# A change to a kernel

A Trainium2 kernel in raw Bass. Each change is traced through the code before it is run; then its result is given, and at the end why.

## The inputs

From the reference program:

~~~python
D_MODEL = 1024
BATCH = 1
SEQ = 1024
DEPTH = 1
GRID_W = 64
CTX_LEN = 256
HEAD_DIM = 64
A_HEADS = 8
A_KV_HEADS = 2
A_WINDOW = 128
A_BLOCK = 128
B_HEADS = 8
NA_MAX_KH = 8
NA_KW = 16
NA_ROW_BLOCK = 2
A_WIDTH = A_HEADS * HEAD_DIM
A_KV_WIDTH = A_KV_HEADS * HEAD_DIM
B_WIDTH = B_HEADS * HEAD_DIM
MIX_WIDTH = A_WIDTH + B_WIDTH
IN_COLS = A_WIDTH + 2 * A_KV_WIDTH + 3 * B_WIDTH
FFN_HIDDEN = -(-8 * D_MODEL // (3 * 256)) * 256
N_MOD = 6
ROPE_BASE = 10000.0
EPS = 1e-6
CHUNK = 64
D_MIX = D_MODEL
D_A = D_MIX // 2
D_B = D_MIX - D_A
A_HEADS_2 = 4
A_HEAD_DIM = D_A // A_HEADS_2
B_HEADS_2 = 4
B_DK = D_B // 2
B_DV = D_B
B_HEAD_K = B_DK // B_HEADS_2
B_HEAD_V = B_DV // B_HEADS_2
B_GATE_RANK = 16
B_GATE_TAU = 16.0
D_FF = 4 * D_MODEL
D_IN = 2 * D_A + 2 * B_DK + 2 * B_DV + B_GATE_RANK
_drawn_inputs = setup_inputs
def setup_inputs(seed=0):
    out = dict(first_inputs(seed))
    for name, value in second_inputs(seed + 1).items():
        if name != "x":
            out[name + "_2"] = value
    return out
def setup_inputs(seed=0):
    import zlib
    import numpy as np
    out = dict(_drawn_inputs(seed))
    spreads = {}
    factors = {'norm1_g': 4.218,
     'qn_a': 8.0,
     'kn_a': 8.0,
     'sink_a': 8.0,
     'qn_b': 8.0,
     'kn_b': 8.0,
     'rpb_b': 8.0,
     'on_a': 3.521,
     'on_b': 3.519,
     'norm2_g': 2.826,
     'gmlp_ln_g_2': 19.262,
     'gmlp_ln_b_2': 45.446,
     'gla_out_g_2': 10.122,
     'gmlp_bs_2': 8.0,
     'gmlp_out_g_2': 6.361,
     'post_mix_g_2': 2.957,
     'pre_ff_g_2': 2.773,
     'post_ff_g_2': 3.1}
    for name, (base, spread) in spreads.items():
        noise = np.random.default_rng([zlib.crc32(name.encode()), seed]).standard_normal(out[name].shape)
        drawn = base * np.exp(spread * noise) if base else spread * noise
        out[name] = __import__('jax').numpy.asarray(drawn.astype(out[name].dtype))
    for name, factor in factors.items():
        out[name] = (out[name] * factor).astype(out[name].dtype)
    return out
~~~

## The kernel

This version passes the check below. Parts that the changes do not touch are left out, as marked.

~~~python
from contextlib import ExitStack
import numpy as np
import concourse.bass as bass
from concourse import mybir
F32 = mybir.dt.float32
F32R = mybir.dt.float32r
ALU = mybir.AluOpType
ACT = mybir.ActivationFunctionType
AX_X = mybir.AxisListType.X
ds = bass.ds
P = 128
D = 1024
S = 1024
# ... lines 14 to 42 left out
def program(nc, t, out):
# ... lines 44 to 136 left out
    with ctx:
        ps = ctx.enter_context(nc.psum_tensor("ps", [P, 8, 512], F32))
# ... lines 139 to 166 left out
        kb_tr, kb_hi, kb_lo = early("kb_tr"), early("kb_hi"), early("kb_lo")
# ... lines 168 to 260 left out
        def norm_tile(pool, j, before, width, groups=1):
# ... lines 262 to 287 left out
        def turn_tile(pe, j, b, before, bank0=4, step=2):
# ... lines 289 to 297 left out
        def turned_hi(act, j, b, before, bank0=4, at=0, step=2):
# ... lines 299 to 301 left out
        def turned_lo(dve, j, b, before, bank0=4, at=0, step=2):
            dve.wait_ge(th_done, before - T_O + j + 1)
            dve.tensor_tensor(tile_cols(ht_lo, j + at), turned(b, bank0, step), tile_cols(ht_hi, j + at).bitcast(F32), ALU.subtract).then_inc(tl_done, 1)
        def norms_pool(pool, n, before, width, groups=1):
# ... lines 306 to 705 left out
        def ctx_keys_lo(dve, b):
            dve.wait_ge(kb_hi, b + 1)
            dve.tensor_tensor(ctx_rows(b, 1), ctx_keys(b), ctx_rows(b, 0).bitcast(F32), ALU.subtract).then_inc(kb_lo, 1)
        A, B = 0, 1
        NB = NT
        def unit(ph, i, n):
            return 32 * ph + NB * i + n
# ... lines 713 to 748 left out
        def keys_through(u):
            return NC + sum(key_side(x) for x in range(u + 1))
# ... lines 751 to 756 left out
        def side_free(pe, u):
            pe.wait_ge(tail_evac, tails_through(u - 1))
            pe.wait_ge(ql_done, queries_through(u - 1))
            pe.wait_ge(kb_lo, keys_through(u - 1))
        def sides_turned(act, u):
            act.wait_ge(qt_done, queries_through(u))
            act.wait_ge(kb_tr, keys_through(u))
# ... lines 764 to 784 left out
        def keys_lo(dve, u):
            dve.wait_ge(kb_hi, keys_through(u))
            for x in range(2):
                done_lo = dve.tensor_tensor(key_rows(u, 1)[:, x], turned_keys()[:, x], key_rows(u, 0)[:, x].bitcast(F32), ALU.subtract)
            done_lo.then_inc(kb_lo, 1)
# ... lines 790 to 792 left out
            pe.wait_ge(dense_evac, D_O)
        def keys_act(act):
            act.wait_ge(*panel_used(P_O - 1))
            first_queries_hi(act)
            wide_evict(act, 3, X_TILES[3][-1])
            for b in range(NC):
                ctx_keys_hi(act, b)
        def keys_dve(dve):
            first_queries_lo(dve)
            ctx_keys_lo(dve, 0)
        def pool_x(pool):
            for r, (_, tiles, heads) in enumerate(X_ROOTS):
                pool_roots(pool, r)
                for x in heads:
                    pool_gains(pool, X_HEADS[x], tiles, 0, x)
        def pool_norms(pool):
            for j in range(6):
                norm_tile(pool, j, T_X, D)
            pool.wait_ge(xn_done, 4)
            for j in (4, 5):
                root_tile(pool, j, T_X, q_nat[:, j, :])
            for j in (6, 7):
                norm_tile(pool, j, T_X, D)
            for j in (6, 7):
                root_tile(pool, j, T_X, q_nat[:, j, :])
            for j in range(NC):
                norm_tile(pool, j, T_C, D)
            for j in range(NC):
                root_tile(pool, j, T_C, ctx_in[:, j, :])
        def pair_cols(ph, i, n):
            return q_nat[:, n, AW * ph + P * i:AW * ph + P * i + P]
        def first_queries():
            return ps[:, 6, :], [q_t[:, 0, part, :] for part in range(2)]
        def turn_first_queries(pe):
            pe.wait_ge(roped, ROPED)
            pe.wait_ge(hg_done, 5)
            for b in range(4):
                mm = pe.transpose(ps[:, 6, b * P:(b + 1) * P], pair_cols(A, 0, b), ident[:, :])
            mm.then_inc(qt_done, 1)
        def first_queries_hi(act):
            source, (hi, _) = first_queries()
            act.wait_ge(qt_done, 1)
            act.activation(hi, source, ACT.Copy).then_inc(qh_done, 1)
        def first_queries_lo(dve):
            source, (hi, lo) = first_queries()
            dve.wait_ge(qh_done, 1)
            dve.tensor_tensor(lo, source, hi.bitcast(F32), ALU.subtract).then_inc(ql_done, 1)
        def turn_queries(pe, half, ph, i, n):
            for b in range(2):
                mm = pe.transpose(side_bank(half)[:, b * P:(b + 1) * P], pair_cols(ph, i, n + b), ident[:, :])
            mm.then_inc(qt_done, 1)
        def query_rows(half, ph, i, n, part):
            if ph == A:
                return side_bank(half), q_t[:, n // 4, part, (n % 4) * P:(n % 4 + 2) * P]
            return side_bank(half).rearrange("p (r c) -> p r c", c=GRID), by_columns(qb_t[i % 2][part][:, :], 2 * n, 4)
        def queries_hi(act, u, half, ph, i, n):
            sides_turned(act, u)
            if ph == A:
                if i:
                    act.wait_ge(s_done, unit(ph, i, n) - NB + 2)
            elif i:
                act.wait_ge(s_done, 32 + NB * (i - 1))
            source, rows = query_rows(half, ph, i, n, 0)
            act.activation(rows, source, ACT.Copy).then_inc(qh_done, 1)
        def queries_lo(dve, half, ph, i, n):
            dve.wait_ge(qh_done, QUERY_GROUPS.index((ph, i, n)) + 1)
            source, low = query_rows(half, ph, i, n, 1)
            _, high = query_rows(half, ph, i, n, 0)
            dve.tensor_tensor(low, source, high.bitcast(F32), ALU.subtract).then_inc(ql_done, 1)
        def queries_of(ph, i, n, part, j):
            rows = slice(HD * j, HD * j + HD)
            if ph == A:
                return q_t[rows, n // 4, part, (n % 4) * P:(n % 4 + 1) * P]
            return qb_t[i % 2][part][rows, n * P:(n + 1) * P]
        def pe_scores(pe, ph, i, n):
            u = unit(ph, i, n)
            first, width = local(n)
            pe.wait_ge(ql_done, query_turn(ph, i, n) + 1)
            if u == 0:
                pe.wait_ge(ka_lo, 3)
# ... lines 873 to 879 stand in the diff
                        mm = pe.matmul(ps[:, 2 * j + bank, at0:at0 + w], queries_of(ph, i, n, x, j),
                                       kt[HD * j:HD * j + HD, 4 if ph == A else i, y, a:a + w], start=(m == 0), stop=(m == 2))
            mm.then_inc(s_done, 1)
        def pe_turn_p(pe, ph, i, n, j):
            u = unit(ph, i, n)
            pe.wait_ge(exp_done, 2 * u + j + 1)
            if u == 0 and j == 0:
                pe.wait_ge(kb_lo, 1)
            if u:
                pe.wait_ge((pa_evac, pb_evac)[j], u)
            for c in range(4):
                mm = pe.transpose(ps[:, 4 + 2 * j, c * P:(c + 1) * P], probs[:, j, c * P:(c + 1) * P], ident[:, :])
            if has_tail(n):
                if j == 0:
                    side_free(pe, u)
                mm = pe.transpose(ps[:, 5, j * P:(j + 1) * P], probs[:, j, 4 * P:5 * P], ident[:, :])
            mm.then_inc(pt_done, 1)
        def pe_sides(pe, u):
            if not has_tail(u % NB) and (key_side(u) or query_sides(u)):
                side_free(pe, u)
            if key_side(u):
                turn_keys(pe, u)
            for half, target in query_sides(u):
                turn_queries(pe, half, *target)
        def act_sides(act, u):
            if key_side(u):
                keys_hi(act, u)
            for half, target in query_sides(u):
                queries_hi(act, u, half, *target)
        def dve_sides(dve, u):
            if key_side(u) and query_sides(u):
                dve.wait_ge(qh_done, queries_through(u))
            if key_side(u):
                keys_lo(dve, u)
            for half, target in query_sides(u):
                queries_lo(dve, half, *target)
        def pe_values(pe, ph, i, n):
            u = unit(ph, i, n)
            pe.wait_ge(pa_evac, u + 1)
            pe.wait_ge(pb_evac, u + 1)
            if has_tail(n):
                pe.wait_ge(tail_evac, tails_through(u))
            if u:
                pe.wait_ge(on_evac, u)
            else:
                pe.wait_ge(kb_lo, NC)
            if u == NB * PAIRS:
                pe.wait_ge(v_in, 16 * COLS)
            every = chunks(n)
            for c, tile in enumerate(every):
                for j in range(2):
                    col = HD * j if ph == A else P * i + HD * j
                    mm = pe.matmul(ps[HD * j:HD * j + HD, 7, 0:P], (v_a if ph == A else v_b)[:, tile, col:col + HD],
                                   prob_t[n % 2][:, j, c * P:(c + 1) * P], start=(c == 0), stop=(c == len(every) - 1))
            mm.then_inc(pv_done, 1)
        def pe_turn_o(pe, ph, i, n):
            pe.wait_ge(ot_evac, unit(ph, i, n) + 1)
            pe.transpose(ps[:, 7, P:2 * P], o_t[:, :], ident[:, :]).then_inc(on_done, 1)
        def each_unit():
            for ph in (A, B):
                for i in range(PAIRS):
                    for n in range(NB):
                        yield ph, i, n
        LAST = (B, PAIRS - 1, NB - 1)
        def attention_pe(pe):
            pe_scores(pe, A, 0, 0)
            for ph, i, n in each_unit():
                ahead, behind = following(ph, i, n), preceding(ph, i, n)
                if ahead:
                    pe_scores(pe, *ahead)
# ... lines 950 to 960 stand in the diff
            u = unit(ph, i, n)
            _, width = local(n)
            act.wait_ge(min_done, 2 * u + j + 1)
            if u:
                act.wait_ge(pt_done, 2 * u - 1 + j)
            low = small[:, j, 2:3]
            first = 7 if ph == A else 8
            act.activation(probs_s[:, j, first:8 + CTX + width], masked_s[:, j, first:8 + CTX + width], ACT.Exp, bias=low,
                           scale=-1.0, accum_out=den[:, n % 2, j, 0:1]).then_inc(exp_done, 1)
        def act_tail(act, ph, i, n):
            u = unit(ph, i, n)
            act.wait_ge(pt_done, 2 * u + 2)
            sides_turned(act, u)
            act.activation(prob_t[n % 2][:, :, 4 * P:5 * P], ps[:, 5, 0:2 * P].rearrange("p (j n) -> p j n", n=P), ACT.Copy).then_inc(tail_evac, 1)
        def act_p(act, ph, i, n):
            u = unit(ph, i, n)
            act.wait_ge(pt_done, 2 * u + 1)
            if u > 1:
                act.wait_ge(pv_done, u - 1)
            act.activation(prob_t[n % 2][:, 0, 0:4 * P], ps[:, 4, :], ACT.Copy).then_inc(pa_evac, 1)
        def act_o(act, ph, i, n):
            u = unit(ph, i, n)
            act.wait_ge(pv_done, u + 1)
            if u:
                act.wait_ge(on_done, u)
            act.activation(o_t[:, :], ps[:, 7, 0:P], ACT.Copy).then_inc(ot_evac, 1)
        QUARTER_AT = [unit(B, 2, 3), unit(B, 2, 5), unit(B, 2, 7), unit(B, 3, 0)]
        def attention_act(act):
            act_exp(act, A, 0, 0, 0)
            act_exp(act, A, 0, 0, 1)
            for ph, i, n in each_unit():
                u = unit(ph, i, n)
                ahead, behind = following(ph, i, n), preceding(ph, i, n)
                if behind:
                    act_o(act, *behind)
                act_p(act, ph, i, n)
                if has_tail(n):
                    act_tail(act, ph, i, n)
                act_sides(act, u)
                for j in range(2):
                    if ahead:
                        act_exp(act, *ahead, j)
                if ph == B and i < 2 and n % 2:
                    sum_a(act, 4 * i + n // 2)
                if u in QUARTER_AT:
                    quarter_act(act, QUARTER_AT.index(u))
                if ph == B and i == PAIRS - 1 and n >= 2:
                    sum_b(act, n - 2)
        def dve_min(dve, ph, i, n, j):
            u = unit(ph, i, n)
            first, width = local(n)
            dve.wait_ge(s_done, u + 1)
            if u:
                dve.wait_ge(exp_done, 2 * u - 1 + j)
            if ph == A and n == 0:
                head = i + 4 * j
                dve.tensor_copy(small[:, j, 3:4], neg_sink[:, head:head + 1])
                dve.tensor_copy(masked_s[:, j, 7:8], neg_sink[:, head:head + 1])
                dve.drain()
            scores = ps[:, 2 * j:2 * j + 2, :].rearrange("p a n -> p (a n)")[:, CTX:2 * CTX + width]
            out = masked[:, j, 0:CTX + width]
            start = small[:, j, 3:4] if ph == A else BIG
            if ph == A:
                dve.wait_ge(band_in, 16)
                at0 = 5 * P if n == 0 else 0
                table = band[:, :, :].rearrange("p a n -> p (a n)")[:, at0:at0 + CTX + width]
            else:
                dve.wait_ge(tab_done, 4 * i + (4 if has_tail(n) else 2))
                table = inner[:, j, :] if has_tail(n) else edge[i % 2][:, j, 0:CTX + width]
            if ph == B and n == 0:
                row = edge[i % 2][:, j, :]
                table = bass.AP(row.tensor, row.offset, [list(row.ap[0]), [CTX + P, 2], [1, CTX]])
                out, scores = (x.rearrange("p (a n) -> p a n", a=2) for x in (out, scores))
            dve.tensor_tensor_reduce(out, scores, table, 1.0, start, ALU.add, ALU.min, small[:, j, 2:3]).then_inc(min_done, 1)
        def dve_p(dve, ph, i, n):
            u = unit(ph, i, n)
            dve.wait_ge(pt_done, 2 * u + 2)
            if u > 1:
                dve.wait_ge(pv_done, u - 1)
            dve.tensor_copy(prob_t[n % 2][:, 1, 0:4 * P], ps[:, 6, :]).then_inc(pb_evac, 1)
        def dve_sums(dve, ph, i, n):
            u = unit(ph, i, n)
# ... lines 1043 to 1048 left out
        def dve_on(dve, ph, i, n):
            u = unit(ph, i, n)
# ... lines 1051 to 1054 left out
        def attention_dve(dve):
# ... lines 1056 to 1058 left out
            for ph, i, n in each_unit():
                u = unit(ph, i, n)
# ... lines 1061 to 1082 left out
        def table_inner(pool, i, j):
            pool.wait_ge(tab_done, 4 * i + 2)
            if i and j == 0:
                pool.wait_ge(min_done, 2 * unit(B, i - 1, NB - 2) + 2)
# ... lines 1087 to 1105 left out
        def sync_attention(sp):
# ... lines 1107 to 1130 left out
            sp.wait_ge(s_done, unit(B, PAIRS - 1, 0))
# ... lines 1132 to 1175 left out
        def sum_b(act, n):
            act.wait_ge(on_evac, unit(B, PAIRS - 1, n) + 1)
# ... lines 1178 to 1273 left out
        def first_out_tile(pe, i):
# ... lines 1275 to 1277 left out
            elif i == 1:
                pe.wait_ge(tail_evac, tails_through(63))
                pe.wait_ge(ql_done, queries_through(63))
                pe.wait_ge(kb_lo, keys_through(63))
# ... lines 1282 to 3296 left out
~~~

## The check

Each version is built for the chip and then run in the instruction-level simulator with its race detector on. The run must end, and the outputs must be finite and agree with the reference within bounds. A version can fail by a data race, a semaphore race, a deadlock, NaN or inf, wrong values, a read of memory that it has not written, or a refusal by the build. The simulator fills memory that was never written with NaN and refuses most reads of bytes that still belong to an earlier tile. The race detector takes semaphore waits and drains, with what follows from them, as order. Queue order serves between TensorE's matmuls and transposes, except in the row-tile case below; on another engine it does not order a compute instruction's write after an earlier compute instruction's read, whatever the distance. It also counts as data races, when nothing orders them, two engines on one PSUM bank and 32-partition quadrant, reads included; two matmuls from different row tiles of one tiling mode into one bank and quadrant; and two Pool instructions in which different Q7 cores both read or both write the same 16 partitions, the cores being counted from each operand's start partition. A wait on an engine's compute instruction covers its earlier compute instructions. Most reads of SBUF or PSUM bytes last written under another tensor's name are refused, padding included.

## Change 1, to the kernel above

~~~diff
--- before.py
+++ after.py
@@ -873,7 +873,7 @@
             else:
                 pe.wait_ge(min_done, 2 * u)
             if u in (32, 33):
-                pe.wait_ge(kb_lo, keys_through(u - 3))
+                pe.wait_ge(kb_lo, keys_through(29 if u == 32 else 31))
             for bank, at0, a, w in [(0, CTX, S, CTX), (1, 0, first * P, width)]:
                 for m, (x, y) in enumerate(((0, 0), (0, 1), (1, 0))):
                     for j in range(2):
@@ -950,11 +950,11 @@
                 else:
                     turn_a(pe, 0)
                     turn_a(pe, 1)
+                pe_sides(pe, unit(ph, i, n))
                 if behind:
                     pe_values(pe, *behind)
                 pe_turn_p(pe, ph, i, n, 0)
                 pe_turn_p(pe, ph, i, n, 1)
-                pe_sides(pe, unit(ph, i, n))
                 if behind:
                     pe_turn_o(pe, *behind)
         def act_exp(act, ph, i, n, j):
~~~

### Trace

1. Hunks in order.
 - Hunk 1, `pe_scores`: for u = 32 the `kb_lo` threshold stays `keys_through(29)`. For u = 33 it goes from `keys_through(30)` to `keys_through(31)`.
 - Hunk 2, `attention_pe`: `pe_sides(u)` moves from after both `pe_turn_p` calls to before `pe_values` and `pe_turn_p`. It touches the side bank, bank 5's tail columns, `qt_done`, `kb_tr`, and the waits on `tail_evac`, `ql_done` and `kb_lo`.

2. Hunk 1: can u = 33 wait for something PE has not yet fed? `pe_scores` for 33 is issued in iteration 32, before `pe_sides(32)`. Keys through 31 were turned by `pe_sides(31)` in iteration 31. ACT reaches `keys_hi` for 31 after `act_p(31)` and any tail, whose transposes were also issued in iteration 31. The threshold is only stronger and its producer is already fed, so this closes.

3. Non-tail units. With `width` growing by a block for inner n and `prob_t` having a fifth chunk, the tail units appear to be n = 1..6 (`has_tail` itself is left out). At u = 0, `side_free` waits `kb_lo >= keys_through(-1) = NC`, now ahead of `pe_turn_p(0)`. Does that deadlock? `keys_dve` supplies only `ctx_keys_lo(dve, 0)`. The second call is in left-out lines, and whether `key_side(0)` or `query_sides(0)` holds is left out too. It stays open and is not used for the verdict. At u = 7 the waits name work of units up to 6, whose transposes are already issued; no cycle appears in the printed lines.

4. Tail units. `pe_sides` has `if not has_tail(u % NB) and (...): side_free(pe, u)`. At a tail unit it therefore waits for nothing itself. The waits were supplied by `if j == 0: side_free(pe, u)` inside `pe_turn_p(u, 0)`, which formerly ran first. Now `turn_keys`/`turn_queries` at a tail unit are issued before that `side_free`. The lost waits are `tail_evac >= tails_through(u-1)`, `ql_done >= queries_through(u-1)` and `kb_lo >= keys_through(u-1)`. Also moved behind the side writes are `exp_done >= 2u+1`, and `pa_evac` and `pb_evac` >= u.

5. Are sides ever turned at a tail unit? First queries cover n = 0..3 of pair (A,0). Group (A,0,4) is needed by scores of unit 4, issued in iteration 3. Group (A,0,6) is needed in iteration 5, and (A,1,0) by scores of unit 8 in iteration 7, before `pe_sides(7)`. All three must be turned in units 0..6. If there are two halves per unit (`side_bank` and `query_sides` are left out), unit 0 holds at most two, so at least one falls in the tail units 1..6. That `act_tail` calls `sides_turned(act, u)` before reading bank 5 agrees with sides at tail units.

6. Is there another order for such a unit, say u = 2? PE has just passed `pe_scores` of unit 3, waiting `min_done >= 6`. `dve_min` of unit 2 waits `s_done >= 3` and `exp_done >= 4`. Those exps of unit 1 were issued by ACT in iteration 0, before `act_p(1)` and `act_tail(1)`. `act_tail(1)` reads `ps[:, 5, 0:2 * P]` in ACT iteration 1. PE's last wait on ACT was `pe_turn_o(0)` on `ot_evac >= 1`, from `act_o` of unit 0, which precedes `act_p(1)`. So neither chain covers the unit 1 tail evacuation or a `queries_hi` of unit 1, if it has one.

7. Could DVE order supply it? If `dve_sides(1)` stood ahead of `dve_min` for unit 2, `min_done` would carry `qh_done` with it where unit 1 has query sides. The body of `attention_dve` is left out. Such cover would need sides in every preceding unit; a preceding tail without sides has only its ACT read, signalled by `tail_evac`, now waited too late.

8. What conflict results? `side_free` guards the side bank by `tail_evac` together with `ql_done` and `kb_lo`, which points to bank 5 shared with the tail. The Trainium skill's PSUM page says two engines on one bank and quadrant at once collide, disjoint columns and reads included. PE's side transpose for u overlaps the ACT evacuation or the DVE subtraction of u-1, and may overwrite the same side columns.

9. The later tail transposes of the same unit: `side_free` covers readers of u-1. ACT and DVE read the new sides only after `act_tail(u)` waits `pt_done >= 2u+2`, since `act_sides` follows it and the lo work waits on hi. That part closes.

10. Weighing: hunk 1 is harmless. The forecast is an unordered PSUM access on the side bank at an early tail unit, because `side_free` now follows the writes it guarded. A deadlock at unit 0 remains possible only through unseen lines.

Verdict before the run: it fails with a data race (chance of passing: 6 in 100).

### Result

The version failed with a data race.

~~~text
PsumBankConflict: PSUM bank conflict (core 0): PE WRITE(ps) and the earlier Activation READ(ps) both use PSUM bank 5, partitions 0-31, and nothing orders them: the earlier instruction is Activation instruction #162 and engine PE is only synchronized with Activation instructions through #160.
Prior Instruction I-5465 : ACT Activation wait:S[kb_tr]>=2 out=[dt.float32r@q_t_102_set+1024:[[2048, 128], [1, 256]]] in=[dt.float32@ps_set+2816:[[4096, 128], [1, 256]], 0, 1, 0] func=ActivationFunctionType.Copy  update:S[qh_done]++1
Current Instruction I-2056 :  PE Matmult out=[dt.float32@ps_set+2816:[[4096, 128], [1, 128]]] in=[dt.float32@ident_49_set:[[128, 128], [1, 128]], dt.float32@k_nat_78_set+128:[[6400, 128], [1, 128]]] start_tensor_calc=True stop_tensor_calc=True is_transpose=True tile_size=(128, 128) tile_position=(0, 0) 
~~~

## Trying a fix

Steps 4 and 8 found this: a tail unit's `pe_sides` waits for nothing. PE's `k_nat` transpose writes bank 5 at `ps+2816`, where Activation #162 (`queries_hi`) reads; PE is synchronized only through #160. The repair must put `side_free` before every side write.

~~~diff
--- before.py
+++ after.py
@@ -896,5 +896,5 @@
             mm.then_inc(pt_done, 1)
         def pe_sides(pe, u):
-            if not has_tail(u % NB) and (key_side(u) or query_sides(u)):
+            if key_side(u) or query_sides(u):
                 side_free(pe, u)
             if key_side(u):
~~~

Every side write now follows `side_free(u)`, which covers the previous units' tail copies and the subtractions that follow their ACT reads. The call in `pe_turn_p` remains for tail units without sides. From PE the named producers need only work issued in earlier iterations, so no cycle shows in printed lines. The unseen body of `attention_dve` could still place `dve_sides` behind something PE now issues later, a modest deadlock risk. Chance of passing: 88 in 100.

The patched version passed the check.

The passing run confirms that waiting in `pe_sides` at every unit that turns sides closes the race, and it showed no deadlock; the patched version was not run on a chip. The patch cures the fault and keeps both hunks. At tail units the side turns stay ahead of `pe_values` and `pe_turn_p`, now behind their own waits; `side_free` in `pe_turn_p` then repeats those waits. The placement of `dve_sides` was a guess at left-out lines.

## Why change 1 failed

The deciding rule is the check's, and it agrees with the Trainium skill's PSUM page: two engines on one bank and quadrant must be ordered. Before the change, a tail unit's side turns stood behind the `side_free` in `pe_turn_p(..., 0)`. By that page an actual overlap on a chip raises `PSUM_COLLISION` and corrupts reads. Here the columns also overlap, so unread queries could be overwritten (not run).

The trace in hindsight. The forecast was right, and step 4 decided it.

Step 6 worked unit 2, while the reported gap likely fits unit 0's copy against unit 1's key turn better. Its open case of `queries_hi` is the kind of reader reported. Steps 3, 5, 7 and 8 leaned on left-out lines: `has_tail`, `query_sides`, the body of `attention_dve` and `side_bank`.

The message settles that side turns write bank 5. It also settles step 7's doubt for this pair: no DVE chain covered it. The patched version keeps the `keys_through(29 if u == 32 else 31)` line, which bears out step 2. It also keeps `pe_sides` ahead of `pe_turn_p` and ran to the end, so the deadlock at unit 0 that step 3 left open does not occur.

To carry over. When a block of writes to a reused buffer is moved earlier on an engine's queue, check whether its buffer-free wait sits inside a neighbouring helper on some branches, here tail units, and list the waits the block loses on each branch.
